# A change to a kernel

A Trainium2 kernel in Tile. Each change is traced through the code before it is run; then its result is given, and at the end why.

## The inputs

From the reference program:

~~~python
D_MODEL = 1024
BATCH = 1
SEQ = 512
DEPTH = 2
HEAD_DIM = 64
N_MIXERS = 4
GROUP_WIDTH = D_MODEL // N_MIXERS
RMS_EPS = 1e-6
ROPE_THETA = 500000.0
ROPE_DIM = HEAD_DIM // 4
NSA_HEADS = GROUP_WIDTH // HEAD_DIM
NSA_KV_DIM = HEAD_DIM
CMP_BLOCK = 32
CMP_STRIDE = 16
SEL_BLOCK = 64
SEL_TOP_N = 16
WINDOW = 512
SEL_Q_BLOCK = 64
WIN_Q_BLOCK = 128
FORCE_SCORE = 1e4
NSA_PROJ = GROUP_WIDTH + 6 * NSA_KV_DIM + 3 * NSA_HEADS
POOL_WINDOWS = (2, 4, 8, 16)
POOL_GROUP = GROUP_WIDTH // len(POOL_WINDOWS)
RWKV_HEADS = GROUP_WIDTH // HEAD_DIM
DECAY_LORA = 64
AAA_LORA = 64
MV_LORA = 32
GATE_LORA = 160
RWKV_GN_EPS = 64e-5
RWKV_PROJ = 3 * GROUP_WIDTH + DECAY_LORA + AAA_LORA + GATE_LORA
DIL_HEADS = GROUP_WIDTH // HEAD_DIM
DIL_PATTERNS = ((128, 1), (512, 4), (2048, 16))
DIL_Q_BLOCK = 128
DIL_PROJ = 3 * GROUP_WIDTH
IN_WIDTH = NSA_PROJ + GROUP_WIDTH + RWKV_PROJ + DIL_PROJ
N_EXPERTS = 16
N_EXPERT_GROUPS = 4
EXPERTS_PER_GROUP = N_EXPERTS // N_EXPERT_GROUPS
~~~

The reference program's inputs, by name, type and shape:

~~~text
x: float32 [1, 512, 1024]
c: float32 [1, 1024]
positions: int32 [1, 512]
ada_w: float32 [2, 1024, 6144]
ada_b: float32 [2, 6144]
norm_mix_g: float32 [2, 1024]
norm_ffn_g: float32 [2, 1024]
w_in: float32 [2, 1024, 2732]
w_out: float32 [2, 1024, 1024]
nsa_q_norm: float32 [2, 64]
nsa_k_norm: float32 [2, 3, 64]
nsa_cmp_pe: float32 [2, 2, 32, 64]
nsa_cmp_w1: float32 [2, 2, 2048, 64]
nsa_cmp_w2: float32 [2, 2, 64, 64]
pool_w: float32 [2, 4, 64, 64]
pool_scale: float32 [2, 256]
rwkv_mu: float32 [2, 1056]
rwkv_w0: float32 [2, 256]
rwkv_w2: float32 [2, 64, 256]
rwkv_a0: float32 [2, 256]
rwkv_a2: float32 [2, 64, 256]
rwkv_g2: float32 [2, 160, 256]
rwkv_k_k: float32 [2, 256]
rwkv_k_a: float32 [2, 256]
rwkv_r_k: float32 [2, 4, 64]
rwkv_ln_w: float32 [2, 256]
rwkv_ln_b: float32 [2, 256]
rwkv_v0: float32 [1, 256]
rwkv_v1: float32 [1, 256, 32]
rwkv_v2: float32 [1, 32, 256]
dil_q_norm: float32 [2, 64]
dil_k_norm: float32 [2, 64]
router_w: float32 [1024, 16]
router_b: float32 [16]
moe_w_gate: float32 [2, 16, 1024, 256]
moe_w_up: float32 [2, 16, 1024, 256]
moe_w_down: float32 [2, 16, 256, 1024]
~~~

## The kernel

This version passes the check below. Parts that the changes do not touch are left out, as marked.

~~~python
import math
from contextlib import ExitStack
from types import SimpleNamespace
import numpy as np
import concourse.bass as bass
import concourse.tile as tile
from concourse import mybir
from concourse._compat import with_exitstack
F32 = mybir.dt.float32
F32R = mybir.dt.float32r
BF = mybir.dt.bfloat16
I32 = mybir.dt.int32
U32 = mybir.dt.uint32
AF = mybir.ActivationFunctionType
OP = mybir.AluOpType
AX = mybir.AxisListType
PSUM = bass.MemoryType.PSUM
DRAM = bass.MemoryType.DRAM
L, D, S = 2, 1024, 512
NT = S // 128
NE, DE = 16, 256
NEG = -1e30
NG, NH = 39, 8
EPS = 1e-6
GN_EPS = 64e-5
EH = math.exp(-0.5)
BIG = 1e9
PROJ, ATT, WOUT, MOE = (900, 800), (300, 400), (600, 1600), (600, 1800)
HAM = 1
CSH = 600
CMAX = 3
ADP = 0
ADG = ("c0","hdone","hdone")
ADL = 0
ADE = "PPPPPPPP"
HWQ = 2
NQ = "VVAV"
SL = -1500
PP = 1
LD = (6,8,8,10,12,16,20,22,28)
PS = 1
KP = 2
XW = 0
XWQ = 2
FLY = 6
OV = 16
PRM = 6
NMX = 14
ET = 1
AT = 1
DN = 2
EU = 3
DEF = 0
AH = 3
PL = 0
NPA = 4
ORD = ("c2","t0","t1","t2")
QF = (1,0,0)
LOADS = (4,18,16,22)
Q_A, KC, VC, KS, VS, KW, VW, GL, UP, ZR = 0, 256, 320, 384, 448, 512, 576, 640, 652, 908
Z_R, Z_K, Z_V, Z_W, Z_A, Z_G = ZR, ZR + 256, ZR + 512, ZR + 768, ZR + 832, ZR + 896
Q_D = ZR + 1056
K_D, V_D = Q_D + 256, Q_D + 512
def _r(a, n):
    return list(range(a, a + n))
CHUNKS = {
# ... lines 67 to 113 left out
_CT = _const_tables()
CGROUPS = {
# ... lines 116 to 120 left out
_CO, _CN = {}, {}
# ... lines 122 to 127 left out
PCOLS = [("gmix", 8), ("mu", 9), ("w0", 2), ("a0", 2), ("kk", 2), ("ka", 2), ("rk", 2), ("lnw", 2),
         ("lnb", 2), ("v0", 2), ("psc", 2), ("gffn", 8)]
_PO = {}
# ... lines 131 to 134 left out
NPC = _o
def pack(inp):
# ... lines 137 to 149 left out
    a["w_out"] = np.ascontiguousarray(
        f["w_out"].reshape(L, 4, 2, 128, 2, 512).transpose(0, 4, 1, 3, 2, 5))
    gu = np.concatenate([f["moe_w_gate"], f["moe_w_up"]], -1).reshape(L, NE, 4, 2, 128, 512)
    a["w_gu"] = np.ascontiguousarray(gu.transpose(0, 1, 2, 4, 3, 5))
    dn = f["moe_w_down"].reshape(L, NE, 2, 128, 2, 512)
    a["w_dn"] = np.ascontiguousarray(dn.transpose(0, 1, 4, 3, 2, 5))
    def col(v, n):
        return v.reshape(L, n, 128).transpose(0, 2, 1)
# ... lines 158 to 179 left out
    rw = np.zeros((D, 32), np.float32)
    rw[:, :NE] = f["router_w"]
    a["rw"] = np.ascontiguousarray(rw.reshape(8, 128, 32).transpose(1, 0, 2))
    a["rb"] = np.ascontiguousarray(f["router_b"].reshape(1, NE))
    return a
def bc(ap, shape):
    return ap.to_broadcast(shape)
class _Clock:
    SEM = 130.0
    def __init__(self, nc):
        self.free = {}
        self.acc = {}
        self.pools = {}
        self.psum = set()
        self.form, self.lock = None, {"DVE": 0.0, "Pool": 0.0}
        self.dma = self.mark = 0.0
        self.off = False
        self.tick, self.cols, self.cold = 0.0, 0.0, True
        self.batch, self.batch_end = set(), 0.0
        nc.push_inst_callback(self.see)
    def alloc(self, tag, bufs, tile_):
        live = self.pools.setdefault(tag, [])
        base = 0.0
        if len(live) == bufs:
            n = min(live, key=self.last)
            base = self.last(n)
            live.remove(n)
            self.acc.pop(n, None)
        live.append(tile_.name)
        if tag in "ab":
            self.psum.add(tile_.name)
        self.acc[tile_.name] = [(0, 128, 0, 1 << 30, base, True, None)]
    def last(self, name):
        return max((a[4] for a in self.acc.get(name, ())), default=0.0)
    @staticmethod
    def region(ap):
        b = ap.bass_ap
        dims = [(int(x), int(y)) for x, y in b.ap]
        if len(dims) < 2:
            return b.tensor.name, 0, 128, 0, 1 << 30
        if dims[0][0] == 0 or "Tile" not in type(b.tensor).__name__:
            return b.tensor.name, 0, 128, 0, 1 << 30
        p0, lo = divmod(int(b.offset), dims[0][0])
        hi = lo + sum((n - 1) * st for st, n in dims[1:]) + 1
        return b.tensor.name, p0, p0 + dims[0][1], lo, hi
# ... lines 225 to 246 left out
    TICK, WARM = 10240 / 3, 3060.0
    def pass_time(self, t, cols=0.0):
        while t >= self.tick + self.TICK:
            self.cold = self.cols < self.WARM
            self.cols = 0.0
            self.tick += self.TICK
        self.cols += cols
# ... lines 254 to 331 left out
    def pe(self):
        return self.free.get("PE", 0.0)
class _Flag:
    done, ready = False, 0.0
class _Side(_Flag):
    def __init__(self, gen):
        self.gen, self.ready, self.wait, self.lead = gen, 0.0, None, None
class _Weaver:
    def __init__(self, clock):
        self.clock, self.sides = clock, []
        self.share, self.lead = PROJ
        self.streak = 0
    def spawn(self, gen, front=False, ready=0.0, lead=None):
        s = _Side(gen)
        s.lead = lead
        s.ready = max(self.clock.pe, ready)
        self.sides.insert(0 if front else len(self.sides), s)
        return s
    def _step(self, s):
        self.clock.mark = s.ready
        try:
            s.wait = next(s.gen)
        except StopIteration:
            s.done = True
            self.sides.remove(s)
        s.ready = self.clock.mark
    def _able(self):
        r = []
        for s in self.sides:
            if s.wait is not None and s.wait.done:
                s.ready, s.wait = max(s.ready, s.wait.ready), None
            if s.wait is None:
                r.append(s)
        return r
    def pace(self, p):
        self.share, self.lead = p
    def _run_ready(self, until=None):
        while until is None or self.clock.pe < until:
            for s in self._able():
                if s.ready + (self.lead if s.lead is None else s.lead) <= self.clock.pe:
                    self._step(s)
                    break
            else:
                return
    def _first(self):
        able = self._able()
        assert able, "streams wait for each other"
        self._step(min(able, key=lambda s: s.ready))
    def run(self, main):
        for r in main:
            self._run_ready(self.clock.pe + (CSH if self.clock.cold and self.streak < CMAX else self.share))
            self.streak = self.streak + 1 if self.clock.cold else 0
            while r is not None and not r.done:
                self._first()
                self._run_ready()
        while self.sides:
            self._first()
@with_exitstack
def fused(ctx: ExitStack, tc: tile.TileContext, A, out, dbg=None):
    nc = tc.nc
    V, SC, PE, GP, SY = nc.vector, nc.scalar, nc.tensor, nc.gpsimd, nc.sync
    ep = ctx.enter_context
    cst = ep(tc.tile_pool(name="cst", bufs=1))
    lay = ep(tc.tile_pool(name="lay", bufs=1))
    smp = ep(tc.tile_pool(name="smp", bufs=11))
    tip = ep(tc.tile_pool(name="tip", bufs=25))
    gp = ep(tc.tile_pool(name="gp", bufs=NG))
    hp = ep(tc.tile_pool(name="hp", bufs=NH))
    pa = ep(tc.tile_pool(name="pa", bufs=NPA, space=PSUM))
    pb = ep(tc.tile_pool(name="pb", bufs=8 - NPA, space=PSUM))
    dr = ep(tc.tile_pool(name="dr", bufs=1, space=DRAM))
    ep(tc.manual_schedule())
    K = _Clock(nc)
    W = _Weaver(K)
    def G(name, shape=(1024,), dt=F32):
        t_ = gp.tile([128] + list(shape), dt, name=name, tag="g")
        K.alloc("g", NG, t_)
        return t_
    def HG(name, shape=(512,), dt=F32):
        t_ = hp.tile([128] + list(shape), dt, name=name, tag="h")
        K.alloc("h", NH, t_)
        return t_
    def SM(name, w=128, dt=F32):
        return smp.tile([128, w], dt, name=name, tag="sm")
    def TI(name, w=64, dt=F32):
        return tip.tile([128, w], dt, name=name, tag="ti")
    def PA(name):
        t_ = pa.tile([128, 512], F32, name=name, tag="a")
        K.alloc("a", NPA, t_)
        return t_
    def PB(name):
        t_ = pb.tile([128, 512], F32, name=name, tag="b")
        K.alloc("b", 8 - NPA, t_)
        return t_
    def dump(name, ap):
        if dbg and name in dbg:
            GP.dma_start(dbg[name], ap)
    def row(src, off, n, parts=128):
        return bass.AP(tensor=src.tensor, offset=src.offset + off, ap=[[0, parts], [1, n]])
    def cgroup(name, tile_=None):
        n = _CN[name]
        t_ = tile_ if tile_ is not None else G("c_" + name)
        GP.dma_start(t_[:, :n], A["const_" + name])
        def get(k):
            g, o, w = _CO[k]
            assert g == name
            return t_[:, o:o + w]
        return get
    C = cgroup("base", cst.tile([128, _CN["base"]], F32, name="cbase"))
    ident = C("ident")
    one1 = cst.tile([128, 1], F32, name="one1")
    V.memset(one1, 1.0)
    oneb = cst.tile([128, 128], BF, name="oneb")
    V.memset(oneb, 1.0)
    xs_d = dr.tile([S, D], F32, name="xs_d")
    dtw = cst.tile([128, 4, 16, 3], BF, name="dtw")
    dti = cst.tile([128, 2, 4, 2], BF, name="dti")
    ioff = cst.tile([128, 2], F32, name="ioff")
    def load_x(src, q=None):
        r = []
        for t in range(NT):
            x_ = G("x")
            (q or SY).dma_start(x_, src[t * 128:(t + 1) * 128])
            r.append(x_)
        return r
    def rsqrt(x_, out_, n):
        xh, t_ = TI("rq_xh", n), TI("rq_t", n)
        V.tensor_scalar(xh, x_, -0.5, None, op0=OP.mult)
        V.tensor_scalar(out_.bitcast(I32), x_.bitcast(I32), 1, 0x7fffffff,
                        op0=OP.logical_shift_right, op1=OP.bitwise_xor)
        V.tensor_scalar(out_, out_, 1.835e-20, None, op0=OP.mult)
        for _ in range(3):
            V.tensor_tensor(t_, out_, out_, op=OP.mult)
            V.tensor_tensor(t_, t_, xh, op=OP.mult)
            V.scalar_tensor_tensor(out_, t_, 1.5, out_, op0=OP.add, op1=OP.mult)
# ... lines 467 to 475 left out
        for _ in range(3):
# ... lines 477 to 482 left out
    def split(src, h_, l_, eng=V):
        SC.activation(h_, src, AF.Copy)
        eng.tensor_tensor(l_, src, h_.bitcast(F32), op=OP.subtract)
    class Stream:
        def __init__(self, units, depth, ahead=1, raw=False, pool=0):
            self.u, self.depth, self.ahead, self.raw, self.cap = units, depth, ahead, raw, len(units)
            self.pool = pool
            self.nl = self.ns = self.i = 0
            self.loaded, self.ready = {}, {}
        def load(self, upto, q=SY):
            while self.nl < min(upto, self.cap):
                src, w = self.u[self.nl]
                v = G("raw")[:, :2 * w].rearrange("p (a b) -> p a b", a=2)
                q.dma_start(v, src)
                self.loaded[self.nl] = v
                self.nl += 1
        def presplit(self, upto, later=None):
            while self.ns < min(upto, self.cap):
                self.load(self.ns + 1)
                v, w = self.loaded.pop(self.ns), self.u[self.ns][1]
                h_ = G("wh", dt=F32R)[:, :2 * w].rearrange("p (a b) -> p a b", a=2)
                l_ = G("wl", dt=F32R)[:, :2 * w].rearrange("p (a b) -> p a b", a=2)
                eng = GP if self.pool and self.ns % self.pool == 0 else V
                if later is None:
                    split(v, h_, l_, eng)
                else:
                    SC.activation(h_, v, AF.Copy)
                    later.append((eng, l_, v, h_))
                self.ready[self.ns] = (h_, l_)
                self.ns += 1
        def get(self, later=None):
            i = self.i
            self.i += 1
            self.load(i + 1)
            if self.raw:
                self.load(i + 1 + self.depth)
                return self.loaded.pop(i)
            self.presplit(i + 1 + self.ahead, later)
            self.load(i + 1 + self.depth)
            return self.ready.pop(i)
    def mm3(o, sh, sl, mh, ml, first, last):
        PE.matmul(o, lhsT=sh, rhs=mh, start=first, stop=False)
        PE.matmul(o, lhsT=sh, rhs=ml, start=False, stop=False)
        PE.matmul(o, lhsT=sl, rhs=mh, start=False, stop=last)
    CORD = ["c0", "c1"] + list(ORD)
    def mix_units(l):
        u = [(A["win_" + n][l, k], len(CHUNKS[n])) for n in CORD for k in range(4)]
        return u + [(A["w_out"][l, j, k], 512) for j in range(2) for k in range(4)]
    def moe_units(l):
        u = []
        gu = lambda e, k: (A["w_gu"][l, e, k], 512)
        dn = lambda e, k: (A["w_dn"][l, e, k], 512)
        u += [gu(0, k) for k in range(4)]
        for e in range(NE):
            if e + 1 < NE:
                u += [gu(e + 1, k) for k in range(DN)]
            u += [dn(e, 0), dn(e, 1)]
            if e + 1 < NE:
                u += [gu(e + 1, k) for k in range(DN, 4)]
        return u
    cc_ = cst.tile([128, 8], F32, name="cc_")
    GP.dma_start(cc_, A["c"])
    zc = cst.tile([128, 8, 63], F32, name="zc")
    V.memset(zc, 0.0)
    th = TI("th", 8)
    SC.activation(th, cc_, AF.Tanh, scale=0.5)
    V.tensor_scalar(th, th, 0.5, 0.5, op0=OP.mult, op1=OP.add)
    V.tensor_tensor(zc[:, :, 31], th, cc_, op=OP.mult)
    MT = cst.tile([128, 512], F32, name="mt")
    MF = {(l, v): _Flag() for l in range(L) for v in range(6)}
    def mod_rows(l):
        GP.memset(MT, 0.0)
        GP.dma_start(MT[0:12], A["ada_b"][l])
        if l + 1 < L:
            GP.dma_start(MT[12:16], A["ada_b"][l + 1, 0:4])
# ... lines 558 to 592 left out
    on1 = cst.tile([128, 63], F32, name="on1")
    V.memset(on1, 0.0)
    V.memset(on1[:, 31:32], 1.0)
    def ada_pool(l, vs, *wait):
# ... lines 597 to 632 left out
        yield
    def brow(j):
        p_ = PB("brow")
        PE.matmul(p_, lhsT=bc(C("sel")[:, j:j + 1], [128, 128]), rhs=MT, start=True, stop=True)
        return p_
    def mcol(p_, j0, n):
        v_ = p_[:, 0:4 * n].rearrange("p (q j) -> p q j", q=4)
        for q in range(4):
            PE.matmul(v_[:, q], lhsT=MT[:, q * 128:(q + 1) * 128], rhs=C("sel")[:, j0:j0 + n], start=True, stop=True)
        return v_
    def qj(ap):
        return ap.rearrange("p (j q) -> p q j", j=2)
    rcs = cst.tile([128, 5, 16], F32, name="rcs")
    rsn = cst.tile([128, 5, 16], F32, name="rsn")
# ... lines 647 to 688 left out
    vfirst = cst.tile([128, 2, 512], F32, name="vfirst")
    def rope(v3, g, tt, np_=128):
        t1, t2 = SM("rp1"), SM("rp2")
        a1 = t1[:np_, :g * 16].rearrange("p (g c) -> p g c", g=g)
        a2 = t2[:np_, :g * 16].rearrange("p (g c) -> p g c", g=g)
        V.tensor_tensor(a1, v3[:, :, 0:16], bc(rcs[:np_, tt, None, :], [np_, g, 16]), op=OP.mult)
        V.tensor_tensor(a2[:, :, 0:8], v3[:, :, 8:16], bc(rsn[:np_, tt, None, 0:8], [np_, g, 8]), op=OP.mult)
        V.tensor_tensor(a2[:, :, 8:16], v3[:, :, 0:8], bc(rsn[:np_, tt, None, 8:16], [np_, g, 8]), op=OP.mult)
        V.tensor_tensor(v3[:, :, 0:16], a1, a2, op=OP.add)
    def square(x_, ms):
        m2 = TI("m2", 2)
        for j in range(2):
            SC.activation(PB("jk"), x_[:, j * 512:(j + 1) * 512], AF.Square, accum_out=m2[:, j:j + 1])
        V.tensor_tensor(ms, m2[:, 0:1], m2[:, 1:2], op=OP.add)
    def rms(xt, n=NT):
        ms = TI("ms", n)
        for t in range(n):
            if t % 2:
                V.tensor_tensor_reduce(G("jk"), xt[t], xt[t], 1.0, 0.0, op0=OP.mult, op1=OP.add,
                                       accum_out=ms[:, t:t + 1])
            else:
                square(xt[t], ms[:, t:t + 1])
        V.tensor_scalar(ms, ms, 1.0 / D, EPS, op0=OP.mult, op1=OP.add)
        rs_ = TI("rs_", n)
        rsqrt(ms, rs_, n)
        return rs_
    pars = {}
    def params(l, q=GP):
        P_ = pars[l] = SimpleNamespace()
        pc = lay.tile([128, NPC], F32, name="pc")
        q.dma_start(pc, A["pcol"][l])
        def col(name, i=0, n=1):
            o, _ = _PO[name]
            return pc[:, o + i:o + i + n]
        pr = lay.tile([128, 384], F32, name="pr")
# ... lines 724 to 733 left out
        omm = lay.tile([128, 9], F32, name="omm")
        hv = lay.tile([128, 10], F32, name="hv")
        def scaled():
            V.tensor_scalar(omm, col("mu", 0, 9), -1.0, 1.0, op0=OP.mult, op1=OP.add)
            for i, nm in enumerate(("w0", "a0", "v0", "ka")):
                V.tensor_scalar(hv[:, 2 * i:2 * i + 2], col(nm, 0, 2), 0.5, None, op0=OP.mult)
            V.tensor_scalar(hv[:, 8:10], hv[:, 6:8], -1.0, 1.0, op0=OP.mult, op1=OP.add)
            V.tensor_scalar(pr[:, 0:64], pr[:, 0:64], -0.125, None, op0=OP.mult)
            V.tensor_scalar(pr[:, 192:256], pr[:, 192:256], -0.125, None, op0=OP.mult)
        P_.col, P_.pr, P_.lw, P_.omm, P_.hv, P_.scaled = col, pr, lw_, omm, hv, scaled
    def layer(l, xt, mixs, moes, nmixs):
        last = l + 1 == L
        P_ = pars.pop(l)
# ... lines 747 to 764 left out
        def transposed(k):
            tp = PB("tp")
            for t in range(NT):
                PE.transpose(tp[:, t * 128:(t + 1) * 128], xt[t][:, k * 128:(k + 1) * 128], ident)
            return tp
# ... lines 770 to 790 left out
            def raise_(k):
                tp = transposed(k)
                if k % 2:
                    V.tensor_copy(hf[k // 2][:, k % 2], tp)
                else:
                    SC.activation(hf[k // 2][:, k % 2], tp, AF.Copy)
            def cols(jj):
                mcv = mcol(PB("mc"), 0, 4)
                hs_ = slice(4 * jj, 4 * jj + 4)
                V.scalar_tensor_tensor(A1[:, hs_], mcv[:, :, 2 + jj], 1.0, col("gmix", 4 * jj, 4), op0=OP.add, op1=OP.mult)
                V.tensor_copy(B1[:, hs_], mcv[:, :, jj])
            def upper_half():
                yield from ada_first(1)
                cols(1)
                yield
                yield from part_of(range(4, 8))
# ... lines 807 to 861 left out
        def shift(u, z, mi, np_=128):
            SC.activation(u[:np_], z[:np_], AF.Copy, scale=omm[:np_, mi:mi + 1])
            V.scalar_tensor_tensor(u[:np_, 1:], z[:np_, 0:511], col("mu", mi)[:np_], u[:np_, 1:],
                                   op0=OP.mult, op1=OP.add)
# ... lines 866 to 883 left out
        def mix_tiles(k):
            if k not in mixH:
                h_, l_ = mixt[k // 2] = G("mH", (2, 512), F32R), G("mL", (2, 512), F32R)
                for j in range(2):
                    mixH[2 * (k // 2) + j], mixL[2 * (k // 2) + j] = h_[:, j], l_[:, j]
        R = cgroup("rwkv")
# ... lines 890 to 925 left out
        def c64(ap):
            return ap.rearrange("p (c i) -> p c i", c=8)
        AR = [G("ar", (8, 2, 64)) for _ in range(2)]
        BK = [G("bk", (8, 2, 64)) for _ in range(2)]
        bv = G("bv", (2, 512))
        pcs = [lay.tile([128, 8], F32, name=f"pcs{i}") for i in range(2)]
# ... lines 932 to 972 left out
        def bonus(i, lw, k_, v_side):
            V.scalar_tensor_tensor(lw, zr[:, i], col("rk", i), k_, op0=OP.mult, op1=OP.mult)
            yield v_side
            yield
            bs = PB("bs")
            PE.matmul(bs, lhsT=R("bones"), rhs=lw, start=True, stop=True)
            V.tensor_tensor(bv[:, i], bs, zv[:, i], op=OP.mult)
        LM = [G("lm", (8, 2, 64)) for _ in range(2)]
        RR = [G("rr", (8, 2, 64)) for _ in range(2)]
        Y, XX = G("Y", (2, 8, 64)), G("X", (2, 8, 64))
        TZ = HG("tz").rearrange("p (r a b) -> p r a b", r=2, a=8)
# ... lines 984 to 987 left out
            def flip(o, i_):
                V.transpose(out=o.rearrange("p a b -> p (a b)"), in_=i_.rearrange("p a b -> p (a b)"))
# ... lines 990 to 1015 left out
                def blocks(ap, odd):
                    return ap.rearrange("p a (n j b) -> p a n j b", j=2, b=b)[:, :, :, odd]
                def cell(ap, o0, q, odd):
                    return ap[o0:o0 + 64, q].rearrange("p (n j b) -> p n j b", j=2, b=b)[:, :, odd]
# ... lines 1020 to 1049 left out
        BKT, UV = {}, {}
# ... lines 1051 to 1090 left out
        def rwkv(kk_side, v_side):
# ... lines 1092 to 1131 left out
            def chunk_out(c):
                rows = slice(64 * (c % 2), 64 * (c % 2) + 64)
                o2 = PB("o2")
                for h in range(4):
                    PE.matmul(o2[rows, h * 64:(h + 1) * 64], lhsT=RR[h % 2][:, c, h // 2],
                              rhs=UV[c][:, h, :], start=True, stop=True)
                SC.activation(osb[rows, c // 2], o2[rows, 0:256], AF.Copy)
                yield
                if c:
# ... lines 1141 to 1150 left out
            for c in range(8):
# ... lines 1152 to 1181 left out
                if c < 7:
# ... lines 1183 to 1195 left out
                    st[c + 1] = sn
                outs_.append(W.spawn(chunk_out(c)))
                if c % 4 == 3:
                    gns.append(W.spawn(group_norm(c // 4, outs_[c - 3:])))
                yield
            for o_ in gns:
# ... lines 1202 to 1217 left out
            for i in range(2):
                SC.activation(mixH[4 + i], sq[:, i], AF.Copy)
                yield
                V.tensor_tensor(mixL[4 + i], sq[:, i], mixH[4 + i].bitcast(F32), op=OP.subtract)
                yield
        gate = G("gate", (2, 512))
        def rwkv_gate():
            for z_, n_ in ((zg, 128), (zgt_t, 32)):
                SC.activation(z_[:n_], z_[:n_], AF.Tanh, scale=0.5)
                V.tensor_scalar(z_[:n_], z_[:n_], 0.5, 0.5, op0=OP.mult, op1=OP.add)
            yield
            for i in range(2):
                ic = slice(i * 128, (i + 1) * 128)
                gps = PB("gps")
                PE.matmul(gps, lhsT=g2a[:, ic], rhs=zg, start=True, stop=False)
                PE.matmul(gps, lhsT=g2b[:, ic], rhs=zgt_t[0:32], start=False, stop=True)
                SC.activation(gate[:, i], gps, AF.Copy)
                yield
        def pool(pu):
# ... lines 1237 to 1269 left out
        def qkprep(raws, ng, dst):
# ... lines 1271 to 1281 left out
            for t in range(NT):
# ... lines 1283 to 1302 left out
                if t % 2 == 0:
                    qk_ = G("qk", (2, 4, 128))
                SC.activation(qk_[:, t % 2].rearrange("p a b -> p (a b)"), tp, AF.Copy)
                dst.append(qk_[:, t % 2])
                yield
        def compress(kv):
# ... lines 1309 to 1335 left out
            VB = lay.tile([128, 256], F32, name="vbt")
# ... lines 1337 to 1354 left out
            kct = lay.tile([128, 32], F32, name="kct")
            V.tensor_copy(kct, ktp[:, 0:32])
            fin["kct"], fin["VB"] = kct, VB
        v_side = W.spawn(rwkv_v())
        kk_side = W.spawn(rwkv_kk(), front=True)
        gate_side = _Flag()
        rk_side = W.spawn(rwkv(kk_side, v_side), front=True)
        def chunk_c2():
            pu, kv = G("pu", (2, 512)), G("kv")
            GP.dma_start(kv[:, 512:544], A["pe"][l])
            yield from cchunk("c2", lambda c, p: SC.activation((pu[:, 0], pu[:, 1], kv[:, 0:512])[c], p, AF.Copy))
            sides["pool"] = W.spawn(pool(pu))
            sides["cmp"] = W.spawn(compress(kv), front=QF[2])
        vd, vsw, sides = [], [], {}
        vdt = [G("vdt") for _ in range(2)]
        vd = [vdt[t // 2][:, (t % 2) * 300:(t % 2) * 300 + 300] for t in range(NT)]
        vsw = [vdt[t // 2][:, 600 + (t % 2) * 128:728 + (t % 2) * 128] for t in range(NT)]
        gates = lay.tile([128, 4, 12], F32, name="gates")
        zgt_t = lay.tile([32, 512], F32, name="zgt_t")
        def ev_t2(t, p):
            SC.activation(vd[t], p[:, :300], AF.Copy)
        def post_t2():
            xp = PB("xgt")
            for t in range(NT):
                SC.activation(gates[:, t], vd[t][:, 256:268], AF.Tanh, scale=0.5)
                PE.transpose(xp[0:32, t * 128:(t + 1) * 128], vd[t][:, 268:300], ident)
            V.tensor_scalar(gates, gates, 0.5, 0.5, op0=OP.mult, op1=OP.add)
            shift(zgt_t, xp, 8, 32)
            yield
            yield from rwkv_gate()
            gate_side.done = True
        def chunk_t2():
            yield from tchunk("t2", ev_t2)
            W.spawn(post_t2(), front=True)
        QA, QD = [], []
        def chunk_t0():
            rawA = [G("rawA", (2, 512)) for _ in range(2)]
            def ev_t0(t, p):
                SC.activation(rawA[t // 2][:, t % 2, 0:384], p[:, 0:384], AF.Copy)
                SC.activation(vsw[t], p[:, 384:512], AF.Copy)
            yield from tchunk("t0", ev_t0)
            sides["qa"] = W.spawn(qkprep(rawA, 6, QA), front=QF[0])
        def chunk_t1():
            rawD = [G("rawD", (2, 512)) for _ in range(2)]
            yield from tchunk("t1", lambda t, p: SC.activation(rawD[t // 2][:, t % 2], p, AF.Copy))
            sides["qd"] = W.spawn(qkprep(rawD, 8, QD), front=QF[1])
        for n_ in ORD:
            yield from {"c2": chunk_c2, "t0": chunk_t0, "t1": chunk_t1, "t2": chunk_t2}[n_]()
        pool_side, cmp_side, qa_side, qd_side = (sides[n_] for n_ in ("pool", "cmp", "qa", "qd"))
        hdone.done = True
        if not ADP:
            W.spawn(ada(l, [(l, v) for v in (2, 4, 3, 5)] + ([] if last else [(l + 1, 1), (l + 1, 0)])))
        W.pace(ATT)
        yield cmp_side
        yield qa_side
        yield qd_side
        AC = cgroup("attn")
# ... lines 1412 to 1443 left out
        def cmp_out(i, sm):
            ctp = PB("ctp")
            PE.transpose(ctp[:, 0:128], sm, ident)
            CP[i] = SM("cpt")
            V.tensor_copy(CP[i], ctp[:, 0:128])
            yield
        def soft(i, kind, hp, br):
            n = (i + 1) * 128
            Q = QA if kind == 0 else QD
# ... lines 1453 to 1455 left out
            P = G("P", (2, 512))
# ... lines 1457 to 1469 left out
        def tpose(i, kind, hp, br, P, den):
# ... lines 1471 to 1475 left out
            for par in range(2):
                SC.activation(P[:, par, :n], P[:, par, :n], AF.Copy, scale=w_[:, par:par + 1])
            yield
            pt = PT[i, kind, hp, br] = G("pt", (2, 512))
            for par in range(2):
# ... lines 1481 to 1484 left out
                if par:
                    SC.activation(pt[:, par, :n], tp[:, :n], AF.Copy)
                else:
                    V.tensor_copy(pt[:, par, :n], tp[:, :n])
        def pv(i, kind, hp):
            if outs:
                yield outs[-1]
            outs.append(_Flag())
            me = outs[-1]
            o = PB("o")
# ... lines 1495 to 1507 left out
            ts_ = slice(i * 128, (i + 1) * 128)
            SC.activation(mixH[k][:, ts_], o[:, 0:128], AF.Copy)
            yield
            V.tensor_tensor(mixL[k][:, ts_], o[:, 0:128], mixH[k][:, ts_].bitcast(F32), op=OP.subtract)
            me.done, me.ready = True, K.pe
        RP = SimpleNamespace()
        ncol = None if last else lay.tile([128, 16], F32, name="ncol")
        def next_cols():
            for v in (1, 0):
                yield MF[l + 1, v]
            V.tensor_copy(ncol.rearrange("p (v j q) -> p q v j", v=2, j=2),
                          mcol(PB("mc"), 12, 4).rearrange("p q (v j) -> p q v j", v=2))
        def router_prep():
            MC = cgroup("moe")
# ... lines 1522 to 1525 left out
            rbt = cm_[:, 256:272]
            SY.dma_start(rbt, row(A["rb"], 0, NE))
            RP.A2 = G("A2", (2, 512))
            SY.dma_start(RP.A2, row(A["prow"], l * 1408 + 384, 1024))
            yield
            RP.trib = lay.tile([128, 128], BF, name="trib")
            V.tensor_copy(RP.trib, MC("tri"))
            RP.iob = lay.tile([128, 128], BF, name="iob")
            V.tensor_copy(RP.iob, MC("iota1"))
            RP.rb5 = lay.tile([128, 16], F32, name="rb5")
            V.tensor_scalar(RP.rb5, rbt, 0.5, None, op0=OP.add)
            RP.w16 = lay.tile([128, 4], F32, name="w16")
# ... lines 1538 to 1540 left out
            for jj in range(2):
                SC.activation(RP.g1s[:, jj], brow(4 + jj), AF.Copy)
                yield
            yield MF[l, 4]
# ... lines 1545 to 1556 left out
            RP.rbias = lay.tile([128, 16], F32, name="rbias")
            V.tensor_copy(RP.rbias, rbp[:, 0:16])
            RP.B2 = G("B2", (2, 512))
            for jj in range(2):
                yield
                V.scalar_tensor_tensor(RP.A2[:, jj], brow(8 + jj), 1.0, RP.A2[:, jj], op0=OP.add, op1=OP.mult)
                SC.activation(RP.B2[:, jj], brow(6 + jj), AF.Copy)
        pairs = []
        for i in (0, 3, 1, 2):
            pairs += [(i, 0, 0, 0), (i, 0, 0, 1), (i, 0, 1, 0), (i, 0, 1, 1), (i, 1, 0, 0), (i, 1, 1, 0)]
        def cmp_branch(i):
            sm = yield from cmp_soft(i)
            yield
            yield from cmp_out(i, sm)
        def pair(p, other, cmp):
            r = soft(*p)
            yield
            yield from tpose(*p, *r)
            if p[1] or p[3]:
                yield other
                yield cmp
                yield from pv(*p[:3])
            yield
        run_ = []
        for j in range(0, len(pairs), 6):
            i = pairs[j][0]
            cmp = W.spawn(cmp_branch(i))
            if j == 18:
                mixs.cap = len(mixs.u)
                mixs.load(27)
                def early_split():
                    later = []
                    mixs.presplit(25, later)
                    yield
                    for eng, l_, v, h_ in later:
                        eng.tensor_tensor(l_, v, h_.bitcast(F32), op=OP.subtract)
                split_side = W.spawn(early_split())
                if not last:
                    W.spawn(next_cols())
                prep_side = W.spawn(router_prep(), front=True)
            for p in pairs[j:j + 6]:
                run_.append(W.spawn(pair(p, run_[-1] if p[3] else None, cmp)))
                yield
                if len(run_) >= FLY:
                    yield run_[-FLY]
        for p in run_:
            yield p
        yield rk_side
        yield pool_side
        yield prep_side
        yield split_side
        W.pace(WOUT)
        xt, XQ, HQ = RP.x, (SY, GP, SC)[XWQ], (SY, GP, SC)[HWQ]
        h2d = dr.tile([S, D], F32, name=f"h2d{l}")
        dst = out if last else xs_d
        rsl = lay.tile([128, 4], F32, name="rsl")
        lgt = lay.tile([128, 64], F32, name="lgt")
        ms2 = lay.tile([128, 4, 2], F32, name="ms2")
        rank = lay.tile([128, 64], F32, name="rank")
        mb = lay.tile([128, 64], BF, name="mb")
        hs = {}
        oh, hsides, normed, tanhed = {}, {}, {}, _Flag()
        def half(t, q):
            xT_ = HG("xT")
            tp = PB("tp2")
            for k in range(4):
                PE.transpose(tp[:, k * 128:(k + 1) * 128], xt[t][:, (4 * q + k) * 128:(4 * q + k + 1) * 128], ident)
            SC.activation(xT_, tp, AF.Copy)
            yield hsides.get((t, q - 1))
            lg = PB("lg")
            for k in range(4):
                PE.matmul(lg[:, 0:16], lhsT=xT_[:, k * 128:(k + 1) * 128], rhs=RP.rwa[:, 4 * q + k], start=k == 0,
                          stop=k == 3)
            yield
            ls_ = lgt[:, t * 16:(t + 1) * 16]
            if q:
                V.tensor_tensor(ls_, ls_, lg[:, 0:16], op=OP.add)
            else:
                V.tensor_copy(ls_, lg[:, 0:16])
        def norm(t, after):
            ms, rs = TI("ms", 1), rsl[:, t:t + 1]
            V.tensor_scalar(ms, ms2[:, t, 0:1], ms2[:, t, 1:2], EPS, op0=OP.add, op1=OP.add)
            yield
            yield from rsqrt_cols(ms, rs, 1)
            after.done, after.ready = True, K.mark
            if NQ[t] == "A":
                SC.activation(hs[t], hs[t], AF.Copy, scale=rs)
                yield
                for j in range(PP):
                    w_ = 1024 // PP
                    js = slice(j * w_, (j + 1) * w_)
                    GP.tensor_tensor(hs[t][:, js], hs[t][:, js], RP.B2.rearrange("p a b -> p (a b)")[:, js], op=OP.add)
            else:
                if t == 3:
                    yield tanhed
                for j in range(2):
                    js = slice(j * 512, (j + 1) * 512)
                    V.scalar_tensor_tensor(hs[t][:, js], hs[t][:, js], rs, RP.B2[:, j], op0=OP.mult, op1=OP.add)
                    if t < 3:
                        yield
            HQ.dma_start(h2d[t * 128:(t + 1) * 128], hs[t])
            if XW == 0 and t == KP:
                keep(xt[:t + 1])
        def keep(xs, t0=0):
            for i, x_ in enumerate(xs):
                XQ.dma_start(dst[(t0 + i) * 128:(t0 + i + 1) * 128], x_)
        def onehot(e, ts, js=(0, 1)):
            if e not in oh:
                oh[e] = HG("oh", (2, 4, 128), BF)
            for j in js:
                for t in ts:
                    V.tensor_scalar(oh[e][:, j, t], RP.iob, rank[:, t * 16 + e + j:t * 16 + e + j + 1], None,
                                    op0=OP.is_equal)
        late = []
        def route():
            lg3 = lgt.rearrange("p (t e) -> p t e", t=4)
            V.tensor_tensor(lg3, lg3, bc(rsl[:, :, None], [128, 4, 16]), op=OP.mult)
            yield
            V.tensor_tensor(lg3, lg3, bc(RP.rbias[:, None, :], [128, 4, 16]), op=OP.add)
            yield
            aff, sel = TI("aff"), TI("sel")
            SC.activation(aff, lgt, AF.Tanh, scale=0.5)
            tanhed.done = True
            yield
            V.scalar_tensor_tensor(sel.rearrange("p (t e) -> p t e", t=4), aff.rearrange("p (t e) -> p t e", t=4),
                                   0.5, bc(RP.rb5[:, None, :], [128, 4, 16]), op0=OP.mult, op1=OP.add)
            yield
            sg4 = sel.rearrange("p (g e) -> p g e", e=4)
            prs = SM("prs")
            p6 = prs[:, 0:96].rearrange("p (g e) -> p g e", e=6)
            V.tensor_tensor(p6[:, :, 0:3], sg4[:, :, 0:3], sg4[:, :, 1:4], op=OP.add)
            V.tensor_tensor(p6[:, :, 3:5], sg4[:, :, 0:2], sg4[:, :, 2:4], op=OP.add)
            V.tensor_tensor(p6[:, :, 5], sg4[:, :, 0], sg4[:, :, 3], op=OP.add)
            yield
            gsc, gmx, gix, ob = TI("gsc", 16), TI("gmx", 4), TI("gix", 4), TI("ob", 16)
            g3, o3 = gsc.rearrange("p (t g) -> p t g", t=4), ob.rearrange("p (t g) -> p t g", t=4)
            V.tensor_reduce(gsc, p6, axis=AX.X, op=OP.max)
            yield
            V.tensor_reduce(gmx, g3, axis=AX.X, op=OP.max)
            yield
            V.tensor_tensor(o3, g3, bc(gmx[:, :, None], [128, 4, 4]), op=OP.is_equal)
            yield
            V.tensor_tensor(o3, o3, bc(RP.w16[:, None, :], [128, 4, 4]), op=OP.mult)
            yield
            V.tensor_reduce(gix, o3, axis=AX.X, op=OP.max)
            yield
            V.tensor_tensor(o3, o3, bc(gix[:, :, None], [128, 4, 4]), op=OP.not_equal)
            yield
            V.scalar_tensor_tensor(sg4, bc(ob[:, :, None], [128, 16, 4]), -BIG, sg4, op0=OP.mult, op1=OP.add)
            yield
            m8, i8 = TI("m8", 32), TI("i8", 32, U32)
            for j in range(NT):
                V.max(m8[:, 8 * j:8 * j + 8], sel[:, 16 * j:16 * j + 16])
            yield
            for j in range(NT):
                V.max_index(i8[:, 8 * j:8 * j + 8], m8[:, 8 * j:8 * j + 8], sel[:, 16 * j:16 * j + 16])
            yield
            o12 = SM("o12")
            V.tensor_tensor(o12.rearrange("p (k t e) -> p k t e", k=2, t=4),
                            bc(C("i16")[:, None, None, :], [128, 2, 4, 16]),
                            bc(i8.rearrange("p (t k) -> p k t", t=4)[:, 0:2, :, None], [128, 2, 4, 16]), op=OP.is_equal)
            yield
            V.tensor_tensor(mb, o12[:, 0:64], o12[:, 64:128], op=OP.add)
            yield
            rps = PB("rps")
            for t in range(NT):
                rs_ = slice(t * 16, t * 16 + 16)
                PE.matmul(rps[:, rs_], lhsT=RP.trib, rhs=mb[:, t * 16:(t + 1) * 16], start=True, stop=t == 0)
                for u in range(t):
                    PE.matmul(rps[:, rs_], lhsT=oneb, rhs=mb[:, u * 16:(u + 1) * 16], start=False, stop=u == t - 1)
            V.scalar_tensor_tensor(rank, rps[:, 0:64], 1.0, mb, op0=OP.add, op1=OP.mult)
            late.append(aff)
        def weights():
            aff = late[0]
            V.tensor_scalar(aff, aff, 0.5, 0.5, op0=OP.mult, op1=OP.add)
            V.tensor_tensor(aff, aff, mb, op=OP.mult)
            gsum = TI("gsum", 4)
            a3 = aff.rearrange("p (t e) -> p t e", t=4)
            V.tensor_reduce(gsum, a3, axis=AX.X, op=OP.add)
            V.reciprocal(gsum, gsum)
            V.tensor_tensor(a3, a3, bc(gsum[:, :, None], [128, 4, 16]), op=OP.mult)
            for j in range(3):
                V.tensor_copy(dtw[:, :, :, j], a3)
                if j < 2:
                    V.tensor_tensor(a3, a3, dtw[:, :, :, j], op=OP.subtract)
        for jj in range(2):
            js = slice(jj * 512, (jj + 1) * 512)
            def evac(t, p_):
                y_ = HG("wo")
                K.mark = 0.0
                V.tensor_tensor(y_, p_, RP.g1s[:, jj], op=OP.mult)
                V.tensor_tensor(xt[t][:, js], xt[t][:, js], y_, op=OP.add)
                SC.activation(PB("jk"), xt[t][:, js], AF.Square, scale=1.0 / 32, accum_out=ms2[:, t, jj:jj + 1])
                mk = K.mark
                if jj:
                    GP.tensor_tensor(hs[t][:, js], xt[t][:, js], RP.A2[:, 1], op=OP.mult)
                    mk = max(mk, K.mark) if t < 3 else mk
                    normed[t] = _Flag()
                    W.spawn(norm(t, normed[t]), front=True, ready=mk, lead=SL)
                hsides[t, jj] = W.spawn(half(t, jj), front=True, ready=mk, lead=None if t < 3 else 0)
            def part(ps, t, wh, wl, u):
                ts_ = slice(t * 128, (t + 1) * 128)
                for i in range(2):
                    k = 2 * u + i
                    mm3(ps, mixH[k][:, ts_], mixL[k][:, ts_], wh[:, i], wl[:, i], k == 0, k == 7)
            if jj == 0:
                moes.load(LD[0])
                ps = [PA("wo") for _ in range(NT)]
                for u in range(4):
                    mixs.ahead = u + 1
                    w_ = mixs.get()
                    for t in range(NT):
                        part(ps[t], t, *w_, u)
                        if u == 3:
# ... lines 1771 to 1773 left out
            else:
                us = [mixs.get() for _ in range(4)]
                for t in range(NT):
                    ps = PA("wo")
                    hs[t] = G("h2")
                    GP.tensor_tensor(hs[t][:, 0:512], xt[t][:, 0:512], RP.A2[:, 0], op=OP.mult)
                    for u in range(4):
                        part(ps, t, *us[u], u)
                        if t == PS and u:
                            moes.presplit(u)
                        if t == 3 and u == 2:
                            yield normed[2]
                        yield
                    evac(t, ps)
                    moes.load(LD[2 + t])
                del us, w_
        moes.load(LD[6])
        yield normed[3]
        g2s = G("g2s", (2, 512))
        for jj in range(2):
            SC.activation(g2s[:, jj], brow(10 + jj), AF.Copy)
        for t in (2, 3):
            yield hsides[t, 1]
        route_side = W.spawn(route(), front=True, lead=SL)
        if PS > 3:
            moes.presplit(3)
        yield route_side
        moes.load(LD[7])
        W.pace(MOE)
        info = {}
        idx = lay.tile([128, 16, 2], I32, name="idx")
        wt = lay.tile([128, 16], F32, name="wt")
        def slots(e0, e1):
            sps = PB("sps")
            n = e1 - e0
            s3 = sps[:, :2 * n].rearrange("p (e c) -> p e c", c=2)
            for e in range(e0, e1):
                for t in range(NT):
                    for j in range(2):
                        PE.matmul(s3[:, e - e0], lhsT=oh[e - e % 2][:, e % 2, t], rhs=dti[:, j, t],
                                  start=t + j == 0, stop=t == 3 and j == 1)
                info[e] = (idx[:, e, 0:1], idx[:, e, 1:2], wt[:, e:e + 1])
            V.tensor_tensor(idx[:, e0:e1], s3, bc(ioff[:, None, :], [128, n, 2]), op=OP.add)
        def slot_weights(e0, e1):
            sps = PB("swt")
            n = e1 - e0
            s3 = sps[:, :3 * n].rearrange("p (e c) -> p e c", c=3)
            for e in range(e0, e1):
                for t in range(NT):
                    PE.matmul(s3[:, e - e0], lhsT=oh[e - e % 2][:, e % 2, t], rhs=dtw[:, t, e], start=t == 0,
                              stop=t == 3)
            V.tensor_reduce(wt[:, e0:e1], s3, axis=AX.X, op=OP.add)
        ga, eT, gu, act = {}, {}, {}, {}
        def gather(e):
            g_ = G("ga")
            GP.indirect_dma_start(out=g_, out_offset=None, in_=h2d,
                                  in_offset=bass.IndirectOffsetOnAxis(ap=info[e][0], axis=0))
            ga[e] = g_
        for e in range(2):
            onehot(0, range(NT), (e,))
            slots(e, e + 1)
            gather(e)
        onehot(2, range(NT))
        slots(2, 4)
        keep(xt if XW == 1 else xt[KP + 1:], 0 if XW == 1 else KP + 1)
        weights()
        slot_weights(0, 4)
        SF = {e: _Flag() for e in range(4, NE, 2)}
        def more_slots(e0, e1):
            for e in range(e0, e1, 2):
                onehot(e, range(NT))
                yield
                slots(e, e + 2)
                slot_weights(e, e + 2)
                oh.pop(e)
                SF[e].done, SF[e].ready = True, K.mark
                yield
        def etrans(e):
            g_ = ga.pop(e)
            h_, l_ = G("eh", (8, 128), F32R), G("el", (8, 128), F32R)
            for q in range(2):
                tp = PB("etp")
                for kk in range(4):
                    k = q * 4 + kk
                    PE.transpose(tp[:, kk * 128:(kk + 1) * 128], g_[:, k * 128:(k + 1) * 128], ident)
                qs = slice(4 * q, 4 * q + 4)
                split(tp, h_[:, qs].rearrange("p a b -> p (a b)"), l_[:, qs].rearrange("p a b -> p (a b)"))
            eT[e] = (h_, l_)
# ... lines 1862 to 1880 left out
        def atrans(e):
            ac = act.pop(e)
            tp = PB("atp")
            for kk in range(2):
                PE.transpose(tp[:, kk * 128:(kk + 1) * 128], ac[:, kk * 128:(kk + 1) * 128], ident)
            hl = HG("ahl", (2, 2, 128), F32R)
            split(tp[:, 0:256], hl[:, 0].rearrange("p a b -> p (a b)"), hl[:, 1].rearrange("p a b -> p (a b)"))
            act[e] = hl
        def down(e):
            hl = act.pop(e)
            yo = G("yo")
            for jj in range(2):
                wh, wl = moes.get()
                dp = PA("dp")
                for i in range(2):
                    mm3(dp, hl[:, 0, i], hl[:, 1, i], wh[:, i], wl[:, i], i == 0, i == 1)
                V.tensor_tensor(yo[:, jj * 512:(jj + 1) * 512], dp, g2s[:, jj], op=OP.mult)
            GP.indirect_dma_start(out=dst, out_offset=bass.IndirectOffsetOnAxis(ap=info[e][1], axis=0),
                                  in_=yo, in_offset=None, bounds_check=S - 1, oob_is_err=False, compute_op=OP.add)
        cmax = lay.tile([128, 1], I32, name="cmax")
        def counts():
            cnp = PB("cnt")
            for t in range(NT):
                PE.matmul(cnp[:, 0:16], lhsT=oneb, rhs=mb[:, t * 16:(t + 1) * 16], start=t == 0, stop=t == 3)
            cmf = TI("cmf", 1)
            V.tensor_reduce(cmf, cnp[:, 0:16], axis=AX.X, op=OP.max)
            V.tensor_copy(cmax, cmf)
        def overflow():
            over = nc.values_load(cmax[0:1, 0:1], min_val=0, max_val=S)
            with tc.If(over > 128):
                ec = lay.tile([128, 16], F32, name="ec")
                GP.iota(ec, pattern=[[1, 16]], base=0, channel_multiplier=0, allow_small_or_imprecise_dtypes=True)
                with tc.For_i(0, NE, 1) as e:
                    em, re_, t_ = TI("em", 16), TI("re_", 4), TI("ot")
                    V.tensor_scalar(em, ec, 0.0, None, op0=OP.is_equal)
# ... lines 1916 to 1930 left out
                    for _ in range(1, NT):
                        V.tensor_scalar(re_, re_, 128.0, None, op0=OP.subtract)
                        sps = PB("sps")
                        oh = HG("oh", (4, 128), BF)
                        for t in range(NT):
                            V.tensor_scalar(oh[:, t], RP.iob, re_[:, t:t + 1], None, op0=OP.is_equal)
                        swt = PB("swt")
                        for t in range(NT):
                            for j in range(2):
                                PE.matmul(sps[:, 0:2], lhsT=oh[:, t], rhs=dti[:, j, t], start=t + j == 0,
                                          stop=t == 3 and j == 1)
                            PE.matmul(swt[:, 0:3], lhsT=oh[:, t], rhs=de[:, t * 3:(t + 1) * 3], start=t == 0,
                                      stop=t == 3)
                        idx_, wt_o = TI("oix", 2, I32), TI("owt", 1)
# ... lines 1945 to 1964 left out
                        tp = PB("atp")
                        for kk in range(2):
                            PE.transpose(tp[:, kk * 128:(kk + 1) * 128], ac[:, kk * 128:(kk + 1) * 128], ident)
                        V.tensor_copy(aT[:, 0:256], tp[:, 0:256])
                        for jj in range(2):
                            wt_ = wts_[jj]
                            SY.dma_start(wt_, A["w_dn"][l, bass.ds(e, 1), jj].rearrange("o p a b -> (o p) a b"))
                            dp = PA("dp")
                            for i in range(2):
                                PE.matmul(dp, lhsT=aT[:, i * 128:(i + 1) * 128], rhs=wt_[:, i], start=i == 0,
                                          stop=i == 1)
                            V.tensor_tensor(yo[:, jj * 512:(jj + 1) * 512], dp, g2s[:, jj], op=OP.mult)
                        GP.indirect_dma_start(out=dst, out_offset=bass.IndirectOffsetOnAxis(ap=idx_[:, 1:2], axis=0),
                                              in_=yo, in_offset=None, bounds_check=S - 1, oob_is_err=False,
                                              compute_op=OP.add)
        for _ in more_slots(4, 8):
            pass
        W.spawn(more_slots(8, NE))
        if XW == 2:
            keep(xt)
        etrans(0)
        moes.load(LD[8], SC)
        for u in range(4):
            if u == 3 and ET:
                gather(2)
                etrans(1)
            gateup(0, u)
            moes.load(moes.i + LOADS[2])
            yield
        for e in range(NE):
            if e + 2 + ET in SF:
                yield SF[e + 2 + ET]
            if e + 2 + ET < NE:
                gather(e + 2 + ET)
            if e == 2:
# ... lines 2000 to 2006 left out
            if e == 13 and not last:
                P2 = pars[l + 1]
                P2.scaled()
                P2.A1, P2.B1 = lay.tile([128, 8], F32, name="nA1"), ncol[:, 0:8]
                V.scalar_tensor_tensor(P2.A1, ncol[:, 8:16], 1.0, P2.col("gmix", 0, 8), op0=OP.add, op1=OP.mult)
            for u in range(4):
                if e + 1 < NE:
                    if u == EU and e + 2 < NE:
                        etrans(e + 2)
                    gateup(e + 1, u)
# ... lines 2017 to 2037 left out
        for t in range(NT):
# ... lines 2039 to 2041 left out
            else:
                SC.activation(x_, xt[t], AF.Copy, scale=rsn_[:, t:t + 1])
            xn.append(x_)
        nxt.append(xn)
    nxt = []
    def program():
        xt = load_x(A["x"])
        params(0)
        ms = [Stream(mix_units(l), 3) for l in range(L)]
        for m_ in ms:
            m_.cap = 24
        es = [Stream(moe_units(l), LOADS[2] - 1, ahead=AH, pool=PL) for l in range(L)]
        for l in range(L):
            yield from layer(l, xt, ms[l], es[l], ms[l + 1] if l + 1 < L else None)
            xt = nxt[-1] if nxt else None
    W.run(program())
    nc.pop_inst_callback()
def kernel(**inputs):
# ... lines 2060 to 2065 left out
    args = {k: nc.dram_tensor(k, a.shape, _mybir.dt.from_np(a.dtype), kind="ExternalInput").ap()
            for k, a in arrays.items()}
    o = nc.dram_tensor("out_0_dram", (S, D), _mybir.dt.float32, kind="ExternalOutput").ap()
# ... lines 2069 to 2073 left out
~~~

## The check

Each version is built for the chip and then run in the instruction-level simulator with its race detector on. The run must end, and the outputs must be finite and agree with the reference within bounds. A version can fail by a data race, a semaphore race, a deadlock, NaN or inf, wrong values, a read of memory that it has not written, or a refusal by the build. The simulator fills memory that was never written with NaN and refuses most reads of bytes that still belong to an earlier tile. Tile gives a tile its slot at its first write; tiles of one tag take their slots in the order in which the code first writes them, while other ready work may be reordered; a deadlock over slots is found when the kernel is built.

## Change 1, to the kernel above

~~~diff
--- before.py
+++ after.py
@@ -33,7 +33,7 @@
 ADG = ("c0","hdone","hdone")
 ADL = 0
 ADE = "PPPPPPPP"
-HWQ = 2
+HWQ = 1
 NQ = "VVAV"
 SL = -1500
 PP = 1
@@ -1615,7 +1615,7 @@
         rank = lay.tile([128, 64], F32, name="rank")
         mb = lay.tile([128, 64], BF, name="mb")
         hs = {}
-        oh, hsides, normed, tanhed = {}, {}, {}, _Flag()
+        oh, hsides, normed, rowed, tanhed = {}, {}, {}, {}, _Flag()
         def half(t, q):
             xT_ = HG("xT")
             tp = PB("tp2")
@@ -1677,6 +1677,8 @@
             aff, sel = TI("aff"), TI("sel")
             SC.activation(aff, lgt, AF.Tanh, scale=0.5)
             tanhed.done = True
+            for jj in range(2):
+                SC.activation(g2s[:, jj], g2p[jj], AF.Copy)
             yield
             V.scalar_tensor_tensor(sel.rearrange("p (t e) -> p t e", t=4), aff.rearrange("p (t e) -> p t e", t=4),
                                    0.5, bc(RP.rb5[:, None, :], [128, 4, 16]), op0=OP.mult, op1=OP.add)
@@ -1752,7 +1754,7 @@
                     GP.tensor_tensor(hs[t][:, js], xt[t][:, js], RP.A2[:, 1], op=OP.mult)
                     mk = max(mk, K.mark) if t < 3 else mk
                     normed[t] = _Flag()
-                    W.spawn(norm(t, normed[t]), front=True, ready=mk, lead=SL)
+                    rowed[t] = W.spawn(norm(t, normed[t]), front=True, ready=mk, lead=SL)
                 hsides[t, jj] = W.spawn(half(t, jj), front=True, ready=mk, lead=None if t < 3 else 0)
             def part(ps, t, wh, wl, u):
                 ts_ = slice(t * 128, (t + 1) * 128)
@@ -1790,14 +1792,15 @@
         moes.load(LD[6])
         yield normed[3]
         g2s = G("g2s", (2, 512))
-        for jj in range(2):
-            SC.activation(g2s[:, jj], brow(10 + jj), AF.Copy)
         for t in (2, 3):
             yield hsides[t, 1]
+        g2p = [brow(10 + jj) for jj in range(2)]
         route_side = W.spawn(route(), front=True, lead=SL)
         if PS > 3:
             moes.presplit(3)
         yield route_side
+        for t in range(NT):
+            yield rowed[t]
         moes.load(LD[7])
         W.pace(MOE)
         info = {}
@@ -1839,8 +1842,8 @@
         weights()
         slot_weights(0, 4)
         SF = {e: _Flag() for e in range(4, NE, 2)}
-        def more_slots(e0, e1):
-            for e in range(e0, e1, 2):
+        def more_slots():
+            for e in range(4, NE, 2):
                 onehot(e, range(NT))
                 yield
                 slots(e, e + 2)
@@ -1977,9 +1980,7 @@
                         GP.indirect_dma_start(out=dst, out_offset=bass.IndirectOffsetOnAxis(ap=idx_[:, 1:2], axis=0),
                                               in_=yo, in_offset=None, bounds_check=S - 1, oob_is_err=False,
                                               compute_op=OP.add)
-        for _ in more_slots(4, 8):
-            pass
-        W.spawn(more_slots(8, NE))
+        W.spawn(more_slots())
         if XW == 2:
             keep(xt)
         etrans(0)
~~~

### Trace

1. The hunks in order.
 - `HWQ = 1`: `HQ` becomes `GP`, so the four `h2d` row writes leave the ScalarE queue for GpSimd's.
 - `rowed` dict added beside `normed`.
 - `route()`: two ScalarE copies of `g2p[jj]` (PSUM, tag "b") into `g2s[:, jj]` (tag "g"), after the tanh.
 - `rowed[t]` keeps the side of `norm(t)`.
 - The old copies of `brow(10 + jj)` go; `g2p` holds two "b" tiles, written before `route` is spawned.
 - `yield rowed[t]` for t = 0..3 after `yield route_side`.
 - `more_slots()` takes no arguments and covers e = 4..14; the eager run over 4 and 6 is removed.

2. `HWQ`. `XQ, HQ = ..., (SY, GP, SC)[HWQ]` gives GP. The write is `HQ.dma_start(h2d[t * 128:(t + 1) * 128], hs[t])`, fp32 SBUF to fp32 DRAM with no transpose, a plain copy that GpSimd may issue. Its reader is the indirect gather, also issued from GP with `in_=h2d`. Does one queue hide an ordering gap? The Trainium skill's DMA page states that two DMAs through the same engine are not ordered and that the completion semaphore must be waited for. `h2d` comes from `dr.tile`, so its accesses are tracked, and a wait is generated for the read after write whatever the queue, provided the write is traced first. That proviso is step 3.

3. Tracing order of `h2d` writes against gathers. `norm(t)` issues its DMA in its last resumption, so the side is done only once the DMA has been traced. For t = 3 the stream stops at `yield tanhed`, and `tanhed.done = True` is set in `route`. Formerly only `route_side` was awaited; now `yield rowed[t]` is awaited for all four before `gather(0)`. `_Side` inherits `done` and `ready`, and `_step` sets `done` at StopIteration. In `run`, `while r is not None and not r.done` skips finished ones and otherwise steps the streams. Can row 3 wait for ever? When `route_side` is done, `tanhed` is already set, so `_able` clears its wait. For t = 0..2 the stream has only bare yields and `rsqrt_cols` (partly left out, unchanged). The wait ends.

4. `rowed` completeness. It is filled in `evac` under `if jj:`, and the `else` branch calls `evac(t, ps)` for t = 0..3 with jj = 1. All four keys exist before they are read.

5. Names in `route`. `g2s` and `g2p` are locals of `layer` bound before `W.spawn(route(), ...)`, so the closure cells are filled at its first step. Its `jj` is local to `route`; the comprehension has its own. The layer's `jj`, used by `evac`, is not needed afterwards. Good.

6. PSUM slots. The "b" pool has 8 - NPA = 4 tiles of one bank. `brow(10)` and `brow(11)` take two and keep them until the ScalarE copies, across two yields of `route`. Could a later "b" tile need a bank whose release comes after it in the code?
 - `route` itself asks for `rps` long after the copies.
 - `yield hsides[t, 1]` for t = 2, 3 has ended those halves before `g2p`.
 - A half for t = 0 or 1, if still open, holds at most one `lg` across a yield; its `tp2` is read at once.
 - `norm` shows no "b" tile in its printed lines.
 - `next_cols` takes one `mc` and reads it at once.
 - `ada` is left out; a late part for layer l + 1 might hold a bank, but two remain beside `g2p`.
 Slots are taken from a free pool at first write, so short tiles cycle through the other two. The printed lines give no third and fourth lasting holder; only `ada` is unseen.

7. Does the variable `g2p` keep the banks through the MoE part? A release depends on all accessors of a tile. The two copies are the last accessors, so the banks return before `sps`. Names such as `AR`, `BK`, `LM` and `hs` likewise live in the layer to its end, so a name cannot be what holds a slot within 39 "g" slots.

8. Values of `g2p`. `brow` multiplies `sel` by `MT`; rows 10 and 11 belong to v = 5. The read moved later, so every ada write traced before the old position still precedes it. The matmul is `start=True, stop=True`, a [128, 512] fp32 output, one bank each. ScalarE may read PSUM and write SBUF. Each `g2s` half is fully written.

9. `g2s` readers. `down(e)` reads `g2s[:, jj]`, first inside the expert loop, far behind `yield route_side`; `overflow` reads it too. The copies come in `route`'s third step, before its end. Its "g" slot is now taken a little later; `moes.load(LD[7])` still follows, so no extra raw tile is ahead of it, and `presplit(3)` is skipped as PS = 1.

10. Neighbours on ScalarE. The tanh waits for VectorE's `lg3`; the copies then wait for the two matmuls, traced earlier. VectorE's `sel` needs only the tanh. No earlier instruction waits on a later one.

11. `more_slots`. Removing the eager run means `info[4..7]` do not exist at the first gathers. Trips with ET = 1:
 - before the loop: `gather(2)`, info from `slots(2, 4)`.
 - e = 0: 3 is not in SF; `gather(3)`, present.
 - e = 1: `yield SF[4]`, then `gather(4)`.
 - e = 2: `gather(5)`, info from the same `slots(4, 6)`.
 - e = 3: `SF[6]`, `gather(6)`; e = 4: 7.
 - e = 11: `SF[14]`; e = 12: 15, the last.
 Every gather has its info. Weights: `slot_weights(e, e + 2)` precedes `SF[e].done`, and `wt[:, 4]` cannot be wanted before expert 4's gather is traced. That closes the suspicion.

12. Slots for `oh`. `onehot(4)` takes one of 8 "h" tiles and yields before `slots`. Between its spawn and e = 1, main can take `ahl` tiles for early experts and whatever `gateup` (left out) takes. At e = 1 `yield SF[4]` forces the side to go on, so `oh[4]` is pending for less than two experts. `oh[0]` and `oh[2]` have their last read in `slot_weights(0, 4)`. The pattern of onehot, yield, slots for e >= 8 is the same generator, with one pending `oh` at most. `sps` and `swt` have no yield between writing and reading. The count stays under eight on the printed lines.

13. Inputs of the later slots: `rank`, `RP.iob`, `dti`, `dtw` and `ioff`. `weights()` writes `dtw` before the spawn, and the next layer rewrites `rank` only after SF[14] was awaited.

14. Weighing. No fault was found. The riskiest new access is the ScalarE read of `g2p` two yields after its matmuls, with two of four banks held; it is closed by the copies standing in `route` before its own `rps`, and by the waits on the halves. The moved DMA queue is closed by `yield rowed[t]`. The remaining doubt is `ada`'s and `gateup`'s unseen tiles. The forecast is that the version passes.

Verdict before the run: it passes the check (chance of passing: 84 in 100).

### Result

The version passed the check.

## Why change 1 passed

A near version produced NaN or inf:

~~~text
NonfiniteError: h2d0_3824 has 14336 nan elements, 10.9375% of the runs that the gather moves
~~~

From that version to this one:

~~~diff
--- before.py
+++ after.py
@@ -1616,5 +1616,5 @@
         mb = lay.tile([128, 64], BF, name="mb")
         hs = {}
-        oh, hsides, normed, tanhed = {}, {}, {}, _Flag()
+        oh, hsides, normed, rowed, tanhed = {}, {}, {}, {}, _Flag()
         def half(t, q):
             xT_ = HG("xT")
@@ -1755,5 +1755,5 @@
                     mk = max(mk, K.mark) if t < 3 else mk
                     normed[t] = _Flag()
-                    W.spawn(norm(t, normed[t]), front=True, ready=mk, lead=SL)
+                    rowed[t] = W.spawn(norm(t, normed[t]), front=True, ready=mk, lead=SL)
                 hsides[t, jj] = W.spawn(half(t, jj), front=True, ready=mk, lead=None if t < 3 else 0)
             def part(ps, t, wh, wl, u):
@@ -1800,4 +1800,6 @@
             moes.presplit(3)
         yield route_side
+        for t in range(NT):
+            yield rowed[t]
         moes.load(LD[7])
         W.pace(MOE)
~~~

The weak place is the order in which the `h2d` row writes and the gathers are traced. `norm` sets `after.done` before its scaling and before `HQ.dma_start(h2d[...], hs[t])`, so `normed[t]` does not promise a written row. Tile can make a gather wait only for a write already traced. Here `yield rowed[t]` holds the stream until all four `norm` sides have ended, each with its DMA traced, before `gather(0)`.

The near version differs only in lacking `rowed` and that wait. Its message, `h2d0_3824 has 14336 nan elements`, is 14 rows of 1024; 14 of a gather's 128 rows is 10.9375%. A gather of layer 0 thus moved 14 rows that were not yet written, because the writing `norm` was traced later. Which tile is not named: t = 3, which waits for `tanhed`, or t = 2, which yields after its ScalarE scaling, are the likely ones.

The kernel before the change, which also passes, has no such wait either. From the printed lines, only the weaver's estimated times put its row writes before the gathers. The rule comes from the code and the message.

On a chip. No chip run of this version is shown, and a pass in the simulator leaves that open.

The trace in hindsight. The forecast was right. Step 3 decided it: all four row writes are traced before `gather(0)` because of `yield rowed[t]`.

Step 6 is false in "no third and fourth lasting holder": its own open halves for t = 0 and t = 1 may each hold one `lg`, two banks beside the two of `g2p`, which makes four of four. The build found no slot deadlock in this version, which settles that doubt and the one over "h" slots in step 12.

Steps 6 and 12 rested on `ada` and `gateup`, which are left out; step 3 took `rsqrt_cols` as ending. The other counts hold: `SF[4]` at e = 1, `SF[14]` at e = 11, and expert 15 gathered at e = 12.

To carry over. When a change moves work between interleaved streams that trace writes and gathers of one DRAM tensor, check that a flag set after the last write's `dma_start` is awaited before the first gather. A flag set earlier in the writing stream, like `normed`, does not order them.
